# Reordering of the mixer's attention, memory key/value and conformer-moment work on ScalarE, VectorE and TensorE, with matching signal lists

A Trainium2 kernel in raw Bass, reviewed for correctness before it was run.

## The reference

~~~python
import jax, jax.numpy as jnp
from jax import lax
import numpy as np
D_MODEL = 1024
BATCH = 1
SEQ = 256
DEPTH = 2
ATT_HEADS = 4
D_ATT = D_MODEL // 2
ATT_DV = D_ATT // ATT_HEADS
ATT_DK = ATT_DV // 2
CC_CH = D_MODEL // 4
CC_GROUPS = 4
CC_K = 31
SC_CH = D_MODEL // 4
SC_K = 3
D_MIX = D_ATT + CC_CH + SC_CH
Q_COLS = ATT_HEADS * 2 * ATT_DK
K_COLS = ATT_HEADS * 2 * ATT_DK
V_COLS = ATT_HEADS * ATT_DV
CC_COLS = 2 * CC_CH
SC_COLS = 3 * SC_CH
D_IN = Q_COLS + K_COLS + V_COLS + CC_COLS + SC_COLS
D_FF = ((8 * D_MODEL // 3 + 255) // 256) * 256
MEM_LEN = 256
XA_HEADS = 4
XA_HD = D_MODEL // XA_HEADS
Q_BLOCK = 128
EPS = 1e-6
kernel_name = "hymba_style_diffattn_conformer_shortconv_hybrid"
def rms_norm(x, g):
    xf = x.astype(jnp.float32)
    y = xf * lax.rsqrt(jnp.mean(xf * xf, axis=-1, keepdims=True) + EPS)
    return (y * g.astype(jnp.float32)).astype(x.dtype)
def layer_norm(x, g, b):
    xf = x.astype(jnp.float32)
    mu = jnp.mean(xf, axis=-1, keepdims=True)
    var = jnp.mean(jnp.square(xf - mu), axis=-1, keepdims=True)
    y = (xf - mu) * lax.rsqrt(var + EPS)
    return (y * g.astype(jnp.float32) + b.astype(jnp.float32)).astype(x.dtype)
def swiglu(h, w_gate, w_up, w_down):
    return (jax.nn.silu(h @ w_gate) * (h @ w_up)) @ w_down
def causal_depthwise_conv(u, w):
    k_w, c = w.shape
    return lax.conv_general_dilated(
        u, w[:, None, :].astype(u.dtype), window_strides=(1,), padding=[(k_w - 1, 0)],
        dimension_numbers=("NWC", "WIO", "NWC"), feature_group_count=c)
def diff_attention(q, k, v, lam, slopes):
    b, t = q.shape[0], q.shape[1]
    n_blocks = t // Q_BLOCK
    kpos = jnp.arange(t)
    scale = ATT_DK ** -0.5
    def block(i):
        start = i * Q_BLOCK
        qb = lax.dynamic_slice_in_dim(q, start, Q_BLOCK, axis=1)
        s = jnp.einsum("bqhcd,bkhcd->bhcqk", qb, k).astype(jnp.float32) * scale
        dist = (start + jnp.arange(Q_BLOCK))[:, None] - kpos[None, :]
        bias = -slopes[:, None, None] * dist.astype(jnp.float32)[None]
        s = jnp.where((dist >= 0)[None, None, None], s + bias[None, :, None], -jnp.inf)
        p = jax.nn.softmax(s, axis=-1)
        a = p[:, :, 0] - lam * p[:, :, 1]
        return jnp.einsum("bhqk,bkhd->bqhd", a.astype(v.dtype), v)
    out = lax.map(block, jnp.arange(n_blocks))
    return jnp.moveaxis(out, 0, 1).reshape(b, t, ATT_HEADS, ATT_DV)
def setup_inputs(seed: int = 0) -> dict:
    key = jax.random.key(seed)
    ks = iter(jax.random.split(key, 40))
    def nrm(shape, scale):
        return jax.random.normal(next(ks), shape, jnp.float32) * scale
    def gain(shape):
        return 1.0 + nrm(shape, 0.02)
    L, D, F = DEPTH, D_MODEL, D_FF
    return {
        "x": nrm((BATCH, SEQ, D), 1.0),
        "mem": nrm((BATCH, MEM_LEN, D), 1.0),
        "ffn1_norm": gain((L, D)),
        "ffn1_w_gate": nrm((L, D, F), D ** -0.5),
        "ffn1_w_up": nrm((L, D, F), D ** -0.5),
        "ffn1_w_down": nrm((L, F, D), F ** -0.5),
        "mix_norm": gain((L, D)),
        "w_in": nrm((L, D, D_IN), D ** -0.5),
        "lam_q1": nrm((L, ATT_DK), 0.1),
        "lam_k1": nrm((L, ATT_DK), 0.1),
        "lam_q2": nrm((L, ATT_DK), 0.1),
        "lam_k2": nrm((L, ATT_DK), 0.1),
        "diff_subln": gain((L, ATT_DV)),
        "cc_dw": nrm((L, CC_K, CC_CH), CC_K ** -0.5),
        "cc_dw_b": nrm((L, CC_CH), 0.01),
        "cc_ln_g": gain((L, CC_CH)),
        "cc_ln_b": nrm((L, CC_CH), 0.01),
        "sc_dw": nrm((L, SC_K, SC_CH), SC_K ** -0.5),
        "w_out": nrm((L, D_MIX, D), D_MIX ** -0.5),
        "xa_norm": gain((L, D)),
        "mem_norm": gain((L, D)),
        "xa_wq": nrm((L, D, XA_HEADS * XA_HD), D ** -0.5),
        "xa_wkv": nrm((L, D, 2 * XA_HEADS * XA_HD), D ** -0.5),
        "xa_wo": nrm((L, XA_HEADS * XA_HD, D), D ** -0.5),
        "ffn2_norm": gain((L, D)),
        "ffn2_w_gate": nrm((L, D, F), D ** -0.5),
        "ffn2_w_up": nrm((L, D, F), D ** -0.5),
        "ffn2_w_down": nrm((L, F, D), F ** -0.5),
        "final_norm": gain((D,)),
    }
def reference(x, mem, ffn1_norm, ffn1_w_gate, ffn1_w_up, ffn1_w_down, mix_norm, w_in,
              lam_q1, lam_k1, lam_q2, lam_k2, diff_subln, cc_dw, cc_dw_b, cc_ln_g, cc_ln_b,
              sc_dw, w_out, xa_norm, mem_norm, xa_wq, xa_wkv, xa_wo, ffn2_norm, ffn2_w_gate,
              ffn2_w_up, ffn2_w_down, final_norm):
    b, t, _ = x.shape
    slopes = 2.0 ** (-8.0 * jnp.arange(1, ATT_HEADS + 1, dtype=jnp.float32) / ATT_HEADS)
    for l in range(DEPTH):
        x = x + 0.5 * swiglu(rms_norm(x, ffn1_norm[l]), ffn1_w_gate[l], ffn1_w_up[l], ffn1_w_down[l])
        z = rms_norm(x, mix_norm[l]) @ w_in[l]
        zq, zk, zv, zc, zs = jnp.split(
            z, np.cumsum([Q_COLS, K_COLS, V_COLS, CC_COLS])[:].tolist(), axis=-1)
        lam_init = 0.8 - 0.6 * float(np.exp(-0.3 * l))
        lam = (jnp.exp(jnp.sum(lam_q1[l].astype(jnp.float32) * lam_k1[l].astype(jnp.float32)))
               - jnp.exp(jnp.sum(lam_q2[l].astype(jnp.float32) * lam_k2[l].astype(jnp.float32)))
               + lam_init)
        q = zq.reshape(b, t, ATT_HEADS, 2, ATT_DK)
        k = zk.reshape(b, t, ATT_HEADS, 2, ATT_DK)
        v = zv.reshape(b, t, ATT_HEADS, ATT_DV)
        o_att = diff_attention(q, k, v, lam, slopes)
        o_att = (rms_norm(o_att, diff_subln[l]) * (1.0 - lam_init)).reshape(b, t, D_ATT)
        ca, cg = jnp.split(zc, 2, axis=-1)
        u = ca * jax.nn.sigmoid(cg)
        u = causal_depthwise_conv(u, cc_dw[l]) + cc_dw_b[l]
        o_cc = jax.nn.silu(layer_norm(u, cc_ln_g[l], cc_ln_b[l]))
        gb, gc, hs = jnp.split(zs, 3, axis=-1)
        o_sc = gb * causal_depthwise_conv(gc * hs, sc_dw[l])
        x = x + jnp.concatenate([o_att, o_cc, o_sc], axis=-1) @ w_out[l]
        hq = (rms_norm(x, xa_norm[l]) @ xa_wq[l]).reshape(b, t, XA_HEADS, XA_HD)
        kv = rms_norm(mem, mem_norm[l]) @ xa_wkv[l]
        mk, mv = jnp.split(kv.reshape(b, MEM_LEN, 2, XA_HEADS, XA_HD), 2, axis=2)
        mk, mv = mk[:, :, 0], mv[:, :, 0]
        s = jnp.einsum("bqhd,bmhd->bhqm", hq, mk).astype(jnp.float32) * (XA_HD ** -0.5)
        p = jax.nn.softmax(s, axis=-1).astype(mv.dtype)
        o = jnp.einsum("bhqm,bmhd->bqhd", p, mv).reshape(b, t, XA_HEADS * XA_HD)
        x = x + o @ xa_wo[l]
        x = x + 0.5 * swiglu(rms_norm(x, ffn2_norm[l]), ffn2_w_gate[l], ffn2_w_up[l], ffn2_w_down[l])
    return rms_norm(x, final_norm)
_drawn_inputs = setup_inputs
def setup_inputs(seed=0):
    import zlib
    import numpy as np
    out = dict(_drawn_inputs(seed))
    spreads = {}
    factors = {'ffn1_norm': 3.739,
     'lam_q1': 3.103,
     'lam_k2': 2.801,
     'diff_subln': 4.854,
     'cc_dw_b': 7.347,
     'cc_ln_g': 6.607,
     'cc_ln_b': 8.0,
     'xa_norm': 8.0,
     'mem_norm': 8.0,
     'ffn2_norm': 6.05,
     'final_norm': 2.745}
    for name, (base, spread) in spreads.items():
        noise = np.random.default_rng([zlib.crc32(name.encode()), seed]).standard_normal(out[name].shape)
        drawn = base * np.exp(spread * noise) if base else spread * noise
        out[name] = __import__('jax').numpy.asarray(drawn.astype(out[name].dtype))
    for name, factor in factors.items():
        out[name] = (out[name] * factor).astype(out[name].dtype)
    return out
~~~

## The kernel before

This version passed the check below.

Parts that the change does not touch are left out, as marked.

~~~python
from contextlib import ExitStack
import concourse.bass as bass
from concourse import mybir
F32 = mybir.dt.float32
F32R = mybir.dt.float32r
BF16 = mybir.dt.bfloat16
ALU = mybir.AluOpType
ACT = mybir.ActivationFunctionType
AX_X = mybir.AxisListType.X
P = 128
EPS = 1e-6
NORMS = ("ffn1_norm", "mix_norm", "xa_norm", "ffn2_norm", "mem_norm")
D, T, L, F = 1024, 256, 2, 2816
HEADS, DK, DV = 4, 64, 128
CC, KC, KS = 256, 31, 3
XH, XD = 4, 256
KD = D // P
TT = T // P
N = 512
CF = P
STEPS = F // CF
LAST = STEPS - 1
BLOCK = 2048
RING = 3 * BLOCK
LOADS = 16
SLOTS_H = 4
OUT_ORDER = (3, 2, 0, 1)
AHEAD = 0
PIECES = ((0, 4),)
FFN_BLOCKS = 3 * STEPS
MIDDLE = 11 + 8 + 4 + 4 + 4
NB = 2 * FFN_BLOCKS + MIDDLE
NIN, NKV, NOUT, NQ, NO = 13, 8, 4, 6, 4
X_PARTS = ((0, 1), (1, 2), (2, 4), (4, 6), (6, 8))
# ... lines 35 to 64 left out
RING_BLOCKS = [((l,) + name, width) for l in range(L) for name, width in layer_blocks(l)]
INDEX = {name: i for i, (name, width) in enumerate(RING_BLOCKS)}
# ... lines 67 to 75 left out
PLACE, BEFORE = ring_places()
LINE = 64
SHIFT = 16
GROUP = 1024
RING_APART = RING + LINE * (RING // GROUP)
# ... lines 81 to 104 left out
PLACE_HI, PLACE_LO = places(hi_is_shifted), places(lo_is_shifted)
TRANSFERS = [2 if (name[1] == "q" and name[2] >= 4) or (name[1] == "in" and name[2] in (7, 8, 9, 10)) or (
# ... lines 107 to 109 left out
A_PAIR = (1, 0, 2, 3)
A_CC, A_SC, A_ATT = 0, 2, 4
C_GAIN = 0
C_SUB = C_GAIN + 8 * len(NORMS)
C_CCW = C_SUB + 1
C_CCB = C_CCW + 2 * KC
C_LNG = C_CCB + 2
C_LNB = C_LNG + 2
C_SCW = C_LNB + 2
C_LAM = C_SCW + 2 * KS
C_INIT = C_LAM + 4 * DK
C_REST = C_INIT + 1
NPAR = C_REST + 1
K_ID = 0
K_MEAN = K_ID + P
K_DIST = K_MEAN + P
NCONST = K_DIST + TT * T
MASKED = 1e30
# ... lines 128 to 137 left out
def hymba_kernel(nc, x_d, mem_d, memT_d, w_d, par_d, const_d, fin_d, out_d):
    ctx = ExitStack()
    with ctx:
        def sb(name, shape, dt=F32):
            return ctx.enter_context(nc.sbuf_tensor(name, shape, dt))
        def sem(name):
            return ctx.enter_context(nc.semaphore(name))
        def overlay(first, second):
            with nc.sbuf_tensor(*first) as early:
                pass
            return early, ctx.enter_context(nc.sbuf_tensor(*second))
# ... lines 149 to 248 left out
        GG = ctx.enter_context(nc.psum_tensor("G", [P, 4, N], F32))
        G = [GG[:, i, :] for i in range(4)]
        DD = ctx.enter_context(nc.psum_tensor("D", [P, 4, N], F32))
        DB = [DD[:, i, :] for i in range(4)]
# ... lines 253 to 289 left out
        s_gu = sem("gate_up_scaled")
        s_silu = sem("silu_ready")
        s_h = sem("h_ready")
        s_hhi = sem("hT_hi_ready")
        s_hlo = sem("hT_lo_ready")
        s_piece = sem("last_piece_summed")
        s_sqr = sem("last_squares_ready")
        s_bias = sem("last_bias_ready")
        s_root = sem("last_root_ready")
        s_recip = sem("last_rinv_ready")
        s_gained = sem("x_times_final_gain")
        s_fin = [sem(f"final_ready{i}") for i in range(4)]
        s_mhi = sem("mem_hi_ready")
        s_mlo = sem("mem_lo_ready")
        conv_pe = signals("conv_pe", ["tokens", "mean", "var"])
        conv_act = signals("conv_act", ["rsq", "sig", "sc0", "acchi", "schi", "sqhi", "std", "cchi"])
        conv_dve = signals("conv_dve", ["gate", "u", "gb", "s", "sc", "acc", "acclo", "sq", "sclo", "sqlo", "norm", "cclo"])
        att_pe = signals("att_pe", "S0 S1 S2 aT0 pv0 aT1 pv1 aT2 pv2 oT0 oT1".split())
        att_act = signals("att_act", ("q0 q1 k0 tokens k1 dist v elam exp0 kv0 kv1 aT0 exp1 kv2 o0 sso0 kv3 aT1 exp2 on0 kv4 aT2 o1 kv5 "
                                      "oT0 oT1").split())
        att_dve = signals("att_dve", ("lam2 qlo0 qlo1 k0 k1 klo0 klo1 max0 max1 lam a0 kvlo0 kvlo1 max2 a1 kvlo2 a2 kvlo3 kvlo4 "
                                      "sso1 kvlo5 on1 oT0 oT1").split())
        att_pool = signals("att_pool", ["bias", "ro0", "ro1"])
        xa_pe = signals("xa_pe", "q0 S0 S1 pT0 pT1 pv0 S2 pv1 S3 pT2 pT3 pv2 pv3".split())
        xa_act = signals("xa_act", "hq0 hq1 exp0 exp1 hq2 pT0 hq3 pT1 oT0 oT1 exp2 exp3 pT2 pT3 oT2 oT3".split())
        xa_dve = signals("xa_dve", "hf0 hf1 hq0 hq1 max0 p0 max1 p1 hf2 pT0 hf3 hq2 hq3 pT1 oT0 max2 oT1 p2 max3 p3 pT2 pT3 oT2 oT3".split())
        SCALE = DK ** -0.5
        XSCALE = XD ** -0.5
        GROUPS = ((0, 0, 4), (1, 0, 2), (1, 2, 2))
        SLOPES = [2.0 ** (-8.0 * (h + 1) / HEADS) for h in range(HEADS)]
        def part(i):
            return slice(PLACE[i], PLACE[i] + RING_BLOCKS[i][1])
        def part_hi(i):
            return slice(PLACE_HI[i], PLACE_HI[i] + RING_BLOCKS[i][1])
        def part_lo(i):
            return slice(PLACE_LO[i], PLACE_LO[i] + RING_BLOCKS[i][1])
# ... lines 326 to 333 left out
        LAST_STAGES = ("ffn1", "out", "o", "ffn2")
        FACTORS = (0.5, 1.0, 1.0, 0.5)
        ENDS = ((0, 0, N), (0, N, D), (1, 0, N), (1, N, D))
# ... lines 337 to 352 left out
        def banks_freed_by(l, f, c):
            return max(n for n in range(c) if set(banks_of(l, f, n)) & set(banks_of(l, f, c)))
        def gain(norm, k):
            c = C_GAIN + 8 * NORMS.index(norm) + k
            return par[:, c:c + 1]
# ... lines 358 to 365 left out
        STORED = ((0, 0, N), (0, N, D), (1, 0, N), (1, N, D))
# ... lines 367 to 377 left out
        K_BANKS = (DB[2], DB[3], G[0], G[1])
        U, GATE, GB, GC, HS = G[0], G[1], G[2], G[3], DB[0]
        SELF_K = (G[0], G[1])
# ... lines 381 to 384 left out
        HQ = (G[0], G[1], DB[0], DB[2])
        HQ_F = (u_sb, gbT, accs, acc)
        def factor(q):
            return std if q % 4 == 2 else rinv_bc
        XA_S = G
        XA_PT = (G[2], G[3], G[0], G[1])
        XA_O = G
        S_BANKS = (DD[:, 0:2, :], GG[:, 0:2, :], GG[:, 2:4, :])
        Q_BANKS = (DB[1], DB[2])
        AT, PV = DB[0], DB[1]
        MEAN, VAR = G[2], G[3]
# ... lines 396 to 521 left out
        def _(act):
            A = nc.scalar.activation
# ... lines 524 to 657 left out
            def mixer(l):
# ... lines 659 to 667 left out
                act.wait_ge(s_rbc, 4 * l + 2)
                A(rinv_sq[:, :], rinv_bc[:, :], ACT.Square).then_inc(conv_act.sem, conv_act.one("rsq"))
                act.wait_ge(conv_dve.sem, conv_dve.at(l, "gate"))
                A(sig[:, :, :], sig[:, :, :], ACT.Sigmoid).then_inc(conv_act.sem, conv_act.one("sig"))
                split(l, "in", 6)
                split(l, "in", 7)
                split(l, "in", 8)
                act.wait_ge(conv_dve.sem, conv_dve.at(l, "s"))
                for c in range(2):
                    last = A(accs[:, c, :], s_pad[:, c, 0:T], ACT.Copy, scale=col(C_SCW + c * KS))
                last.then_inc(conv_act.sem, conv_act.one("sc0"))
                split(l, "in", 9)
                q_hi(0)
# ... lines 681 to 683 left out
                def self_k_hi(ch):
                    act.wait_ge(att_dve.sem, att_dve.at(l, f"k{ch}"))
                    A(qk_hi[:, HEADS + 2 * ch:HEADS + 2 * ch + 2, :], k_sb[:, 2 * ch:2 * ch + 2, :], ACT.Copy
                      ).then_inc(att_act.sem, att_act.one(f"k{ch}"))
                self_k_hi(0)
                split(l, "in", 12)
                act.wait_ge(conv_pe.sem, conv_pe.at(l, "tokens"))
                if l == 0:
                    A(rmem_bc[:, :], DB[3][:, 0:T], ACT.Copy).then_inc(s_mrbc, 1)
                A(rinv[:, :].rearrange("p (t c) -> p t c", c=1), DB[3][:, T:].rearrange("p (t c) -> p t c", t=TT)[:, :, 0:1],
                  ACT.Copy).then_inc(att_act.sem, att_act.one("tokens"))
                self_k_hi(1)
                split(l, "kv", 0)
# ... lines 697 to 699 left out
                for g, (t, h0, n) in enumerate(GROUPS):
                    W = P * (t + 1)
                    for i in range(n):
                        last = A(s_groups[g][:, 0, i * W:(i + 1) * W], const[:, K_DIST + t * T:K_DIST + t * T + W], ACT.Copy,
                                 scale=qslopes[:, t, h0 + i:h0 + i + 1])
                last.then_inc(att_act.sem, att_act.one("dist"))
                split(l, "kv", 1)
                act.wait_ge(s_blk, INDEX[l, "in", 0] + 13)
                for t in range(TT):
                    last = A(v_sb[:, t, :], G[2 + t][:, :], ACT.Copy, scale=rinv[:, t:t + 1])
                last.then_inc(att_act.sem, att_act.one("v"))
                act.wait_ge(att_dve.sem, att_dve.at(l, "lam2"))
                A(elam[:, :], lam2[:, :], ACT.Exp).then_inc(att_act.sem, att_act.one("elam"))
                act.wait_ge(s_rmem, 1)
                def exp(g):
                    t, _, n = GROUPS[g]
                    W = P * (t + 1)
                    act.wait_ge(att_dve.sem, att_dve.at(l, f"max{g}"))
                    if g:
                        act.wait_ge(att_pe.sem, att_pe.at(l, f"aT{g - 1}"))
                    for c in range(2):
                        for i in range(n):
                            w = slice(i * W, (i + 1) * W)
                            at = slice(c * n + i, c * n + i + 1)
                            last = A(e_pair[:, c, w], s_groups[g][:, c, w], ACT.Exp, bias=nmx[:, g, at],
                                     accum_out=den[:, at])
                    last.then_inc(att_act.sem, att_act.one(f"exp{g}"))
                def aT_copy(g):
                    act.wait_ge(att_pe.sem, att_pe.at(l, f"aT{g}"))
                    A(probT[:, :, :], AT[:, :].rearrange("p (k t) -> p k t", k=4), ACT.Copy
                      ).then_inc(att_act.sem, att_act.one(f"aT{g}"))
                def o_copy(t):
                    act.wait_ge(att_pe.sem, att_pe.at(l, ("pv0", "pv2")[t]))
                    for h in range(HEADS):
                        last = A(o_sb[:, h, :], PV[:, h * DV:(h + 1) * DV], ACT.Copy, scale=rsum[:, t, h:h + 1])
                    last.then_inc(att_act.sem, att_act.one(f"o{t}"))
                def k_hi(i):
                    act.wait_ge(s_blk, INDEX[l, "kv", 0] + i + 1)
                    A(kx_hi[:, 2 * i:2 * i + 2, :], pair(K_BANKS[i]), ACT.Copy
                      ).then_inc(att_act.sem, att_act.one(f"kv{i}"))
                def v_hi(ch):
                    act.wait_ge(s_blk, INDEX[l, "kv", 0] + 2 * ch + 2)
                    for b in range(2):
                        last = A(vx_hi[:, b, (ch - 2) * N:(ch - 1) * N], kv_banks(ch)[b][:, :], ACT.Copy,
                                 scale=rmem[:, b:b + 1])
                    last.then_inc(att_act.sem, att_act.one(f"kv{ch + 2}"))
                split(l, "kv", 2)
                exp(0)
                k_hi(0)
                split(l, "kv", 3)
                k_hi(1)
                aT_copy(0)
                exp(1)
                split(l, "kv", 4)
                k_hi(2)
                o_copy(0)
                act.drain()
                for h in range(HEADS):
                    last = A(on_sb[:, 0, h, :], o_sb[:, h, :], ACT.Square, accum_out=sso[:, 0, h:h + 1])
                last.then_inc(att_act.sem, att_act.one("sso0"))
                split(l, "kv", 5)
                k_hi(3)
                aT_copy(1)
                exp(2)
                act.wait_ge(conv_dve.sem, conv_dve.at(l, "acc"))
                A(a_hi[:, A_ATT, :], halves_sum[:, 0, :], ACT.Copy).then_inc(conv_act.sem, conv_act.one("acchi"))
                split(l, "kv", 6)
                act.wait_ge(att_pool.sem, att_pool.at(l, "ro0"))
                for h in range(HEADS):
                    last = A(on_sb[:, 0, h, :], o_sb[:, h, :], ACT.Copy, scale=ro[:, 0, h:h + 1])
                last.then_inc(att_act.sem, att_act.one("on0"))
                split(l, "kv", 7)
                act.wait_ge(conv_dve.sem, conv_dve.at(l, "sc"))
                A(a_hi[:, A_SC:A_SC + 2, :], accs[:, :, :], ACT.Copy).then_inc(conv_act.sem, conv_act.one("schi"))
                act.wait_ge(conv_dve.sem, conv_dve.at(l, "sq"))
                A(a_hi[:, A_ATT + 2, :], halves_sum[:, 1, :], ACT.Copy).then_inc(conv_act.sem, conv_act.one("sqhi"))
                v_hi(2)
                aT_copy(2)
                split(l, "out", 0)
                act.wait_ge(conv_pe.sem, conv_pe.at(l, "var"))
                A(std[:, :], VAR[:, 0:T], ACT.Sqrt, bias=eps[:, 0:1]).then_inc(conv_act.sem, conv_act.one("std"))
                split(l, "out", 1)
                o_copy(1)
                act.wait_ge(conv_dve.sem, conv_dve.at(l, "norm"))
                for c in range(2):
                    A(sq[:, c, :], acc[:, c, :], ACT.Silu, scale=col(C_LNG + c), bias=col(C_LNB + c))
                act.drain()
                A(a_hi[:, A_CC:A_CC + 2, :], sq[:, :, :], ACT.Copy).then_inc(conv_act.sem, conv_act.one("cchi"))
                v_hi(3)
                def o_hi(t):
                    act.wait_ge(att_pe.sem, att_pe.at(l, f"oT{t}"))
                    A(a_hi[:, A_ATT:, tok(t)], G[2 + t][:, :].rearrange("p (h t) -> p h t", h=HEADS), ACT.Copy,
                      scale=gsub[:, 0:1]).then_inc(att_act.sem, att_act.one(f"oT{t}"))
# ... lines 793 to 800 left out
            def cross(l):
# ... lines 802 to 806 left out
                def hq_hi_part(h):
                    act.wait_ge(xa_dve.sem, xa_dve.at(l, f"hf{h}"))
                    A(hq_hi[:, 2 * h:2 * h + 2, :], HQ_F[h][:, :, :], ACT.Copy).then_inc(xa_act.sem, xa_act.one(f"hq{h}"))
                def exp(h):
                    act.wait_ge(xa_dve.sem, xa_dve.at(l, f"max{h}"))
                    for t in range(TT):
                        last = A(e_sb[:, h % 2, t, :], s_sb[:, t, 0:T], ACT.Exp, bias=nmx[:, 0, 2 * (h % 2) + t:2 * (h % 2) + t + 1],
                                 accum_out=den[:, 2 * (h % 2) + t:2 * (h % 2) + t + 1])
                    last.then_inc(xa_act.sem, xa_act.one(f"exp{h}"))
                def pT_hi(h):
                    act.wait_ge(xa_pe.sem, xa_pe.at(l, f"pT{h}"))
                    A(p_hi[:, 2 * (h % 2):2 * (h % 2) + 2, :], pair(XA_PT[h]), ACT.Copy
                      ).then_inc(xa_act.sem, xa_act.one(f"pT{h}"))
                def oT_hi(h):
                    act.wait_ge(xa_pe.sem, xa_pe.at(l, f"pv{h}"))
                    A(a_hi[:, 2 * h:2 * h + 2, :], pair(XA_O[h]), ACT.Copy).then_inc(xa_act.sem, xa_act.one(f"oT{h}"))
                hq_hi_part(0)
                hq_hi_part(1)
# ... lines 825 to 858 left out
            def scaled(i):
                t, lo, hi = STORED[i]
                act.wait_ge(s_recip, t + 1)
                act.wait_ge(s_gained, t + 1)
                A(y[:, t, lo:hi], y[:, t, lo:hi], ACT.Copy, scale=rinv[:, t:t + 1]).then_inc(s_fin[i], 1)
            for p, (t, lo, hi) in enumerate(ENDS):
                act.drain()
# ... lines 866 to 879 left out
        def _(dve):
            V = nc.vector
# ... lines 882 to 887 left out
            def low_part(q, k):
                dve.wait_ge(s_ahi, 8 * q + k + 1)
                V.scalar_tensor_tensor(a_lo[:, k, :], x[:, k, :] if q else first_x(k), gain(NORMS[q % 4], k),
                                       a_hi[:, k, :].bitcast(F32), ALU.mult, ALU.subtract).then_inc(s_alo, 1)
            def x_update(q, j):
                if j < 3:
# ... lines 894 to 1046 left out
            def mixer(l):
# ... lines 1048 to 1082 left out
                def short_conv():
# ... lines 1084 to 1089 left out
                    V.tensor_tensor(accs[:, :, :], accs[:, :, :], gbT[:, :, :], ALU.mult
                                    ).then_inc(conv_dve.sem, conv_dve.one("sc"))
                def q_lo(ch):
                    dve.wait_ge(att_act.sem, att_act.at(l, f"q{ch}"))
                    h = slice(2 * ch, 2 * ch + 2)
                    V.tensor_tensor(qk_lo[:, h, :], pair(Q_BANKS[ch]), qk_hi[:, h, :].bitcast(F32), ALU.subtract
                                    ).then_inc(att_dve.sem, att_dve.one(f"qlo{ch}"))
                def k_scaled(ch):
                    dve.wait_ge(s_blk, INDEX[l, "in", 0] + 10 + ch)
                    V.tensor_tensor(k_sb[:, 2 * ch:2 * ch + 2, :], pair(SELF_K[ch]), twice(rinv_bc), ALU.mult
                                    ).then_inc(att_dve.sem, att_dve.one(f"k{ch}"))
                def k_lo(ch):
                    dve.wait_ge(att_act.sem, att_act.at(l, f"k{ch}"))
                    h = slice(HEADS + 2 * ch, HEADS + 2 * ch + 2)
                    V.tensor_tensor(qk_lo[:, h, :], k_sb[:, 2 * ch:2 * ch + 2, :], qk_hi[:, h, :].bitcast(F32), ALU.subtract
                                    ).then_inc(att_dve.sem, att_dve.one(f"klo{ch}"))
                taps(range(0, 2))
                split(l, "in", 6)
# ... lines 1108 to 1110 left out
                V.tensor_tensor(gbT[:, :, :], pair(GB), twice(rinv_bc), ALU.mult)
                dve.wait_ge(conv_act.sem, conv_act.at(l, "rsq"))
                V.tensor_tensor(gch[:, :, :], pair(GC), twice(rinv_sq), ALU.mult
                                ).then_inc(conv_dve.sem, conv_dve.one("gb"))
                taps(range(4, 7))
                dve.wait_ge(s_blk, INDEX[l, "in", 0] + 7)
                V.tensor_tensor(s_pad[:, :, KS - 1:], pair(HS), gch[:, :, :], ALU.mult
                                ).then_inc(conv_dve.sem, conv_dve.one("s"))
                split(l, "in", 8)
                taps(range(7, 8))
# ... lines 1121 to 1137 left out
                split(l, "kv", 1)
                def kx_lo_part(i):
                    dve.wait_ge(att_act.sem, att_act.at(l, f"kv{i}"))
                    k = slice(2 * i, 2 * i + 2)
                    V.tensor_tensor(kx_lo[:, k, :], pair(K_BANKS[i]), kx_hi[:, k, :].bitcast(F32), ALU.subtract
                                    ).then_inc(att_dve.sem, att_dve.one(f"kvlo{i}"))
                def vx_lo_part(ch):
                    dve.wait_ge(att_act.sem, att_act.at(l, f"kv{ch + 2}"))
                    for b in range(2):
                        w = slice((ch - 2) * N, (ch - 1) * N)
                        last = V.scalar_tensor_tensor(vx_lo[:, b, w], kv_banks(ch)[b][:, :], rmem[:, b:b + 1],
                                                      vx_hi[:, b, w].bitcast(F32), ALU.mult, ALU.subtract)
                    last.then_inc(att_dve.sem, att_dve.one(f"kvlo{ch + 2}"))
                def scores(g):
                    t, h0, n = GROUPS[g]
                    W = P * (t + 1)
                    dve.wait_ge(att_pe.sem, att_pe.at(l, f"S{g}"))
                    if g == 0:
                        dve.wait_ge(att_pool.sem, att_pool.at(l, "bias"))
                        dve.wait_ge(att_act.sem, att_act.at(l, "dist"))
                    for c in (1, 0):
                        for i in range(n):
# ... lines 1160 to 1164 left out
                    V.tensor_scalar(nmx[:, g, 0:2 * n], nmx[:, g, 0:2 * n], -1.0, None, ALU.mult
                                    ).then_inc(att_dve.sem, att_dve.one(f"max{g}"))
                def combine(g):
                    t, h0, n = GROUPS[g]
                    W = P * (t + 1)
                    dve.wait_ge(att_act.sem, att_act.at(l, f"exp{g}"))
                    V.reciprocal(rden[:, 0:n], den[:, n:2 * n])
                    V.reciprocal(rsum[:, t, h0:h0 + n], den[:, 0:n])
# ... lines 1173 to 1175 left out
                    for i in range(n):
                        w = slice(i * W, (i + 1) * W)
                        last = V.scalar_tensor_tensor(e_pair[:, 0, w], e_pair[:, 1, w], rden[:, i:i + 1],
                                                      e_pair[:, 0, w], ALU.mult, ALU.subtract)
                    last.then_inc(att_dve.sem, att_dve.one(f"a{g}"))
                def o_squares(t):
                    dve.wait_ge(att_act.sem, att_act.at(l, f"o{t}"))
                    for h in range(HEADS):
                        last = V.scalar_tensor_tensor(on_sb[:, t, h, :], o_sb[:, h, :], 1.0, o_sb[:, h, :],
                                                      ALU.mult, ALU.mult, accum_out=sso[:, t, h:h + 1])
                    last.then_inc(att_dve.sem, att_dve.one(f"sso{t}"))
                def o_norm(t):
                    dve.wait_ge(att_pool.sem, att_pool.at(l, f"ro{t}"))
                    for h in range(HEADS):
                        last = V.tensor_scalar(on_sb[:, t, h, :], o_sb[:, h, :], ro[:, t, h:h + 1], None, ALU.mult)
                    last.then_inc(att_dve.sem, att_dve.one(f"on{t}"))
                scores(0)
                scores(1)
                dve.wait_ge(att_act.sem, att_act.at(l, "elam"))
                V.scalar_tensor_tensor(lam[:, :], elam[:, 0:1], col(C_INIT), elam[:, 1:2], ALU.add, ALU.subtract
                                       ).then_inc(att_dve.sem, att_dve.one("lam"))
                taps(range(22, 24))
                combine(0)
                kx_lo_part(0)
                split(l, "kv", 2)
                split(l, "kv", 3)
                kx_lo_part(1)
                scores(2)
                combine(1)
                split(l, "kv", 4)
                kx_lo_part(2)
                taps(range(24, 26))
                split(l, "kv", 5)
                taps(range(26, 31))
                V.tensor_tensor(acc[:, :, :], acc[:, :, :], acc2[:, :, :], ALU.add)
                dve.drain()
                V.tensor_tensor(halves_sum[:, 0, :], acc[:, 0, :], acc[:, 1, :], ALU.add
                                ).then_inc(conv_dve.sem, conv_dve.one("acc"))
                combine(2)
                dve.wait_ge(conv_act.sem, conv_act.at(l, "acchi"))
                V.tensor_tensor(a_lo[:, A_ATT, :], halves_sum[:, 0, :], a_hi[:, A_ATT, :].bitcast(F32),
                                ALU.subtract).then_inc(conv_dve.sem, conv_dve.one("acclo"))
                kx_lo_part(3)
                split(l, "kv", 6)
                dve.wait_ge(conv_pe.sem, conv_pe.at(l, "mean"))
                for c in range(2):
                    V.tensor_tensor(acc[:, c, :], acc[:, c, :], MEAN[:, 0:T], ALU.subtract)
                dve.drain()
                V.tensor_tensor(sq[:, :, :], acc[:, :, :], acc[:, :, :], ALU.mult)
                dve.drain()
                V.tensor_tensor(halves_sum[:, 1, :], sq[:, 0, :], sq[:, 1, :], ALU.add
                                ).then_inc(conv_dve.sem, conv_dve.one("sq"))
                dve.wait_ge(conv_act.sem, conv_act.at(l, "schi"))
                V.tensor_tensor(a_lo[:, A_SC:A_SC + 2, :], accs[:, :, :], a_hi[:, A_SC:A_SC + 2, :].bitcast(F32),
                                ALU.subtract).then_inc(conv_dve.sem, conv_dve.one("sclo"))
                dve.wait_ge(conv_act.sem, conv_act.at(l, "sqhi"))
                V.tensor_tensor(a_lo[:, A_ATT + 2, :], halves_sum[:, 1, :], a_hi[:, A_ATT + 2, :].bitcast(F32),
                                ALU.subtract).then_inc(conv_dve.sem, conv_dve.one("sqlo"))
                split(l, "kv", 7)
                vx_lo_part(2)
                split(l, "out", 0)
                dve.wait_ge(conv_act.sem, conv_act.at(l, "std"))
                V.reciprocal(std[:, :], std[:, :])
                dve.drain()
                for c in range(2):
                    last = V.tensor_tensor(acc[:, c, :], acc[:, c, :], std[:, :], ALU.mult)
                last.then_inc(conv_dve.sem, conv_dve.one("norm"))
                split(l, "out", 1)
                o_squares(1)
                vx_lo_part(3)
                dve.wait_ge(conv_act.sem, conv_act.at(l, "cchi"))
                V.tensor_tensor(a_lo[:, A_CC:A_CC + 2, :], sq[:, :, :],
                                a_hi[:, A_CC:A_CC + 2, :].bitcast(F32), ALU.subtract
                                ).then_inc(conv_dve.sem, conv_dve.one("cclo"))
                o_norm(1)
                def o_lo(t):
                    dve.wait_ge(att_act.sem, att_act.at(l, f"oT{t}"))
                    V.scalar_tensor_tensor(a_lo[:, A_ATT:, tok(t)], G[2 + t][:, :].rearrange("p (h t) -> p h t", h=HEADS),
                                           gsub[:, 0:1], a_hi[:, A_ATT:, tok(t)].bitcast(F32), ALU.mult, ALU.subtract
                                           ).then_inc(att_dve.sem, att_dve.one(f"oT{t}"))
                split(l, "out", 2)
                o_lo(0)
# ... lines 1258 to 1264 left out
            def cross(l):
# ... lines 1266 to 1269 left out
                def hq_scaled(h):
                    if h == 0:
                        dve.wait_ge(xa_pe.sem, xa_pe.at(l, "q0"))
                    else:
                        dve.wait_ge(s_blk, INDEX[l, "q", 0] + 3 + h)
# ... lines 1275 to 1289 left out
                def normalise(h):
                    dve.wait_ge(xa_act.sem, xa_act.at(l, f"exp{h}"))
                    V.reciprocal(rden[:, 0:2], den[:, 2 * (h % 2):2 * (h % 2) + 2])
                    dve.drain()
# ... lines 1294 to 1343 left out
            V.memset(xs[:, :], XSCALE)
            V.memset(acc[:, 0, 0:P], 0.0).then_inc(s_zero, 1)
            dve.wait_ge(s_init, 1)
            for l in range(L):
# ... lines 1348 to 1379 left out
        def _(pe):
            M = nc.tensor.matmul
            TR = nc.tensor.transpose
# ... lines 1383 to 1702 left out
            def mixer(l):
                first_blocks(l, 4 * l + 1)
                def tokens():
                    if l == 0:
                        pe.wait_ge(s_rmem, 1)
                        for t in range(TT):
                            TR(DB[3][:, tok(t)], rmem[:, t:t + 1].to_broadcast([P, P]), ident)
                    for t in range(TT):
                        last = TR(DB[3][:, T + t * P:T + (t + 1) * P], rinv_bc[:, tok(t)], ident)
                    last.then_inc(conv_pe.sem, conv_pe.one("tokens"))
                four_columns(INDEX[l, "in", 4], (GB, GC), range(4))
                four_columns(INDEX[l, "in", 5], (GB, GC), range(4, 8))
                def head_pair(i, bank):
                    whi, wlo = weights(INDEX[l, "in", i])
                    head_columns(a_hi, a_lo, whi, wlo, bank, range(KD), T).then_inc(s_blk, 1)
                head_pair(6, HS)
                pe.wait_ge(conv_act.sem, conv_act.at(l, "rsq"))
                head_pair(7, Q_BANKS[0])
                head_pair(8, Q_BANKS[1])
                pe.wait_ge(conv_dve.sem, conv_dve.at(l, "u"))
                head_pair(9, SELF_K[0])
                head_pair(10, SELF_K[1])
                tokens()
                pe.wait_ge(conv_dve.sem, conv_dve.at(l, "gb"))
                wide(l, "in", 11, a_hi, a_lo, G[2:4], range(4))
                wide(l, "in", 12, a_hi, a_lo, G[2:4], range(4, 8))
                PRODUCTS = ((qk_hi, qk_hi), (qk_hi, qk_lo), (qk_lo, qk_hi))
                def S(g):
                    t, h0, n = GROUPS[g]
                    W = P * (t + 1)
# ... lines 1733 to 1740 left out
                    last.then_inc(att_pe.sem, att_pe.one(f"S{g}"))
                def aT(g):
                    t, _, n = GROUPS[g]
                    pe.wait_ge(att_dve.sem, att_dve.at(l, f"a{g}"))
                    for k in range(n * (t + 1)):
                        last = TR(AT[:, k * P:(k + 1) * P], e_pair[:, 0, k * P:(k + 1) * P], ident)
                    last.then_inc(att_pe.sem, att_pe.one(f"aT{g}"))
                def pv(g):
                    t, h0, n = GROUPS[g]
                    pe.wait_ge(att_act.sem, att_act.at(l, f"aT{g}"))
                    if g == 1:
                        pe.wait_ge(att_act.sem, att_act.at(l, "o0"))
                    for i in range(n):
                        d = slice((h0 + i) * DV, (h0 + i + 1) * DV)
                        for k in range(t + 1):
                            last = M(PV[:, d], probT[:, i * (t + 1) + k, :], v_sb[:, k, d], start=k == 0, stop=k == t)
                    last.then_inc(att_pe.sem, att_pe.one(f"pv{g}"))
                pe.wait_ge(conv_dve.sem, conv_dve.at(l, "s"))
                pe.wait_ge(att_dve.sem, att_dve.at(l, "klo1"))
                S(0)
                S(1)
                S(2)
                pe.wait_ge(s_mlo, KD * (l + 1))
                def moment(event, k, bank):
                    pe.wait_ge(conv_dve.sem, conv_dve.at(l, {"mean": "acclo", "var": "sqlo"}[event]))
                    M(bank[:, 0:T], mean_r[:, :], a_hi[:, k, :], start=True, stop=False)
                    M(bank[:, 0:T], mean_r[:, :], a_lo[:, k, :], start=False, stop=True
                      ).then_inc(conv_pe.sem, conv_pe.one(event))
                BETWEEN = {5: lambda: moment("mean", A_ATT, MEAN), 6: lambda: moment("var", A_ATT + 2, VAR)}
                def kv(i):
                    if i == 2:
                        pe.wait_ge(att_dve.sem, att_dve.at(l, "max1"))
                    if i in (4, 6):
                        pe.wait_ge(att_dve.sem, att_dve.at(l, f"kvlo{i // 2 - 1}" if i == 4 else "kvlo3"))
                    if i == 1:
                        pe.wait_ge(att_act.sem, att_act.at(l, "tokens"))
                    if i == 2:
                        head_columns_high_first(m_hi, m_lo, INDEX[l, "kv", i], K_BANKS[i]).then_inc(s_blk, 1)
                        return
                    if i < 4:
                        whi, wlo = weights(INDEX[l, "kv", i])
                        head_columns(m_hi, m_lo, whi, wlo, K_BANKS[i], range(KD), T).then_inc(s_blk, 1)
                        return
                    wide(l, "kv", i, m_hi, m_lo, kv_banks(i // 2), range(4 * (i % 2), 4 * (i % 2) + 4),
                         between=BETWEEN.get(i), at_end=begin_out if i == 7 else None)
                def begin_out():
                    pe.wait_ge(conv_dve.sem, conv_dve.at(l, "sclo"))
                    pe.wait_ge(att_act.sem, att_act.at(l, "o1"))
                    whi, _ = weights(INDEX[l, "out", 0])
                    high_channel_products(0, a_hi, a_lo, whi, 0, 2 * A_PAIR[0], True)
                kv(0)
                kv(1)
                aT(0)
                kv(2)
                pv(0)
                kv(3)
                aT(1)
                kv(4)
                pv(1)
                kv(5)
                aT(2)
                kv(6)
                pv(2)
                kv(7)
                def out(i, between=None):
                    k = 2 * A_PAIR[i]
                    down(l, "out", i, a_hi, a_lo, (k, k + 1), False, between=between)
                def columns_free():
                    pe.wait_ge(att_dve.sem, att_dve.at(l, "kvlo4"))
                def o_transposes(t):
                    norms = (att_act, att_dve)[t]
                    pe.wait_ge(norms.sem, norms.at(l, f"on{t}"))
                    for h in range(HEADS):
                        last = TR(G[2 + t][:, h * P:(h + 1) * P], on_sb[:, t, h, :], ident)
                    last.then_inc(att_pe.sem, att_pe.one(f"oT{t}"))
                k = 2 * A_PAIR[0]
                first_down(l, "out", 0, a_hi, a_lo, (k, k + 1), columns_free, begun=True)
                o_transposes(0)
                pe.wait_ge(conv_dve.sem, conv_dve.at(l, "cclo"))
                out(1, between=lambda: o_transposes(1))
                pe.wait_ge(att_dve.sem, att_dve.at(l, "oT1"))
                out(2)
                k = 2 * A_PAIR[3]
                last_down(4 * l + 1, a_hi, a_lo, (k, k + 1))
            def cross(l):
                pe.wait_ge(att_dve.sem, att_dve.at(l, "kvlo5"))
                first_queries(l, 4 * l + 2)
                def S(h):
# ... lines 1829 to 1836 left out
                def pT(h, tiles=range(TT)):
# ... lines 1838 to 1844 left out
                    if tiles[-1] == TT - 1:
                        last.then_inc(xa_pe.sem, xa_pe.one(f"pT{h}"))
                def pv(h):
                    pe.wait_ge(xa_dve.sem, xa_dve.at(l, f"pT{h}"))
                    for d in range(2):
                        out = XA_O[h][:, d * T:(d + 1) * T]
                        w = slice((2 * h + d) * P, (2 * h + d + 1) * P)
                        for k in range(2):
# ... lines 1853 to 1855 left out
                            last = M(out, vx_lo[:, k, w], p_hi[:, p, :], start=False, stop=(d, k) == (1, 1))
                    last.then_inc(xa_pe.sem, xa_pe.one(f"pv{h}"))
                def o(h, between=None, midway=None):
                    pe.wait_ge(xa_dve.sem, xa_dve.at(l, f"oT{h}"))
# ... lines 1860 to 1884 left out
def kernel(**inputs):
# ... lines 1886 to 1965 left out
    args = [nc.dram_tensor(k, v.shape, F32, kind="ExternalInput").ap() for k, v in arrays.items()]
    out = nc.dram_tensor("out_dram", (T, D), F32, kind="ExternalOutput").ap()
# ... lines 1968 to 1971 left out
~~~

## The change

The mixer overlaps self-attention, the cross-attention key/value projection and the convolution branch's layer norm. The change issues the four key blocks back to back on TensorE and has ScalarE and VectorE split and evacuate them earlier. The attention groups' transposes and products move later, some of them inside kv6. The event lists are permuted to follow the new program order, so that named waits still resolve to the right counts and the engines spend less time waiting on each other.

~~~diff
--- before.py
+++ after.py
@@ -301,14 +301,14 @@
         s_fin = [sem(f"final_ready{i}") for i in range(4)]
         s_mhi = sem("mem_hi_ready")
         s_mlo = sem("mem_lo_ready")
         conv_pe = signals("conv_pe", ["tokens", "mean", "var"])
-        conv_act = signals("conv_act", ["rsq", "sig", "sc0", "acchi", "schi", "sqhi", "std", "cchi"])
-        conv_dve = signals("conv_dve", ["gate", "u", "gb", "s", "sc", "acc", "acclo", "sq", "sclo", "sqlo", "norm", "cclo"])
+        conv_act = signals("conv_act", ["rsq", "sig", "sc0", "acchi", "sqhi", "schi", "std", "cchi"])
+        conv_dve = signals("conv_dve", ["gate", "u", "gb", "s", "sc", "acc", "acclo", "sq", "sqlo", "sclo", "norm", "cclo"])
         att_pe = signals("att_pe", "S0 S1 S2 aT0 pv0 aT1 pv1 aT2 pv2 oT0 oT1".split())
-        att_act = signals("att_act", ("q0 q1 k0 tokens k1 dist v elam exp0 kv0 kv1 aT0 exp1 kv2 o0 sso0 kv3 aT1 exp2 on0 kv4 aT2 o1 kv5 "
+        att_act = signals("att_act", ("q0 q1 k0 tokens k1 dist v elam exp0 kv0 kv1 kv2 kv3 aT0 exp1 exp2 aT1 o0 sso0 aT2 kv4 on0 o1 kv5 "
                                       "oT0 oT1").split())
-        att_dve = signals("att_dve", ("lam2 qlo0 qlo1 k0 k1 klo0 klo1 max0 max1 lam a0 kvlo0 kvlo1 max2 a1 kvlo2 a2 kvlo3 kvlo4 "
+        att_dve = signals("att_dve", ("lam2 qlo0 qlo1 k0 k1 klo0 klo1 max0 max1 lam a0 kvlo0 max2 kvlo1 kvlo2 a1 kvlo3 a2 kvlo4 "
                                       "sso1 kvlo5 on1 oT0 oT1").split())
         att_pool = signals("att_pool", ["bias", "ro0", "ro1"])
         xa_pe = signals("xa_pe", "q0 S0 S1 pT0 pT1 pv0 S2 pv1 S3 pT2 pT3 pv2 pv3".split())
         xa_act = signals("xa_act", "hq0 hq1 exp0 exp1 hq2 pT0 hq3 pT1 oT0 oT1 exp2 exp3 pT2 pT3 oT2 oT3".split())
@@ -747,35 +747,35 @@
                 exp(0)
                 k_hi(0)
                 split(l, "kv", 3)
                 k_hi(1)
+                split(l, "kv", 4)
+                k_hi(2)
+                split(l, "kv", 5)
+                k_hi(3)
                 aT_copy(0)
                 exp(1)
-                split(l, "kv", 4)
-                k_hi(2)
+                split(l, "kv", 6)
+                act.wait_ge(conv_dve.sem, conv_dve.at(l, "acc"))
+                A(a_hi[:, A_ATT, :], halves_sum[:, 0, :], ACT.Copy).then_inc(conv_act.sem, conv_act.one("acchi"))
+                exp(2)
+                aT_copy(1)
                 o_copy(0)
                 act.drain()
                 for h in range(HEADS):
                     last = A(on_sb[:, 0, h, :], o_sb[:, h, :], ACT.Square, accum_out=sso[:, 0, h:h + 1])
                 last.then_inc(att_act.sem, att_act.one("sso0"))
-                split(l, "kv", 5)
-                k_hi(3)
-                aT_copy(1)
-                exp(2)
-                act.wait_ge(conv_dve.sem, conv_dve.at(l, "acc"))
-                A(a_hi[:, A_ATT, :], halves_sum[:, 0, :], ACT.Copy).then_inc(conv_act.sem, conv_act.one("acchi"))
-                split(l, "kv", 6)
+                act.wait_ge(conv_dve.sem, conv_dve.at(l, "sq"))
+                A(a_hi[:, A_ATT + 2, :], halves_sum[:, 1, :], ACT.Copy).then_inc(conv_act.sem, conv_act.one("sqhi"))
+                split(l, "kv", 7)
+                aT_copy(2)
+                act.wait_ge(conv_dve.sem, conv_dve.at(l, "sc"))
+                A(a_hi[:, A_SC:A_SC + 2, :], accs[:, :, :], ACT.Copy).then_inc(conv_act.sem, conv_act.one("schi"))
+                v_hi(2)
                 act.wait_ge(att_pool.sem, att_pool.at(l, "ro0"))
                 for h in range(HEADS):
                     last = A(on_sb[:, 0, h, :], o_sb[:, h, :], ACT.Copy, scale=ro[:, 0, h:h + 1])
                 last.then_inc(att_act.sem, att_act.one("on0"))
-                split(l, "kv", 7)
-                act.wait_ge(conv_dve.sem, conv_dve.at(l, "sc"))
-                A(a_hi[:, A_SC:A_SC + 2, :], accs[:, :, :], ACT.Copy).then_inc(conv_act.sem, conv_act.one("schi"))
-                act.wait_ge(conv_dve.sem, conv_dve.at(l, "sq"))
-                A(a_hi[:, A_ATT + 2, :], halves_sum[:, 1, :], ACT.Copy).then_inc(conv_act.sem, conv_act.one("sqhi"))
-                v_hi(2)
-                aT_copy(2)
                 split(l, "out", 0)
                 act.wait_ge(conv_pe.sem, conv_pe.at(l, "var"))
                 A(std[:, :], VAR[:, 0:T], ACT.Sqrt, bias=eps[:, 0:1]).then_inc(conv_act.sem, conv_act.one("std"))
                 split(l, "out", 1)
@@ -1195,28 +1195,28 @@
                 V.scalar_tensor_tensor(lam[:, :], elam[:, 0:1], col(C_INIT), elam[:, 1:2], ALU.add, ALU.subtract
                                        ).then_inc(att_dve.sem, att_dve.one("lam"))
                 taps(range(22, 24))
                 combine(0)
+                split(l, "kv", 2)
                 kx_lo_part(0)
-                split(l, "kv", 2)
+                scores(2)
                 split(l, "kv", 3)
                 kx_lo_part(1)
-                scores(2)
-                combine(1)
+                taps(range(24, 26))
                 split(l, "kv", 4)
                 kx_lo_part(2)
-                taps(range(24, 26))
+                taps(range(26, 29))
                 split(l, "kv", 5)
-                taps(range(26, 31))
+                combine(1)
+                taps(range(29, 31))
                 V.tensor_tensor(acc[:, :, :], acc[:, :, :], acc2[:, :, :], ALU.add)
                 dve.drain()
                 V.tensor_tensor(halves_sum[:, 0, :], acc[:, 0, :], acc[:, 1, :], ALU.add
                                 ).then_inc(conv_dve.sem, conv_dve.one("acc"))
-                combine(2)
+                kx_lo_part(3)
                 dve.wait_ge(conv_act.sem, conv_act.at(l, "acchi"))
                 V.tensor_tensor(a_lo[:, A_ATT, :], halves_sum[:, 0, :], a_hi[:, A_ATT, :].bitcast(F32),
                                 ALU.subtract).then_inc(conv_dve.sem, conv_dve.one("acclo"))
-                kx_lo_part(3)
                 split(l, "kv", 6)
                 dve.wait_ge(conv_pe.sem, conv_pe.at(l, "mean"))
                 for c in range(2):
                     V.tensor_tensor(acc[:, c, :], acc[:, c, :], MEAN[:, 0:T], ALU.subtract)
@@ -1224,14 +1224,15 @@
                 V.tensor_tensor(sq[:, :, :], acc[:, :, :], acc[:, :, :], ALU.mult)
                 dve.drain()
                 V.tensor_tensor(halves_sum[:, 1, :], sq[:, 0, :], sq[:, 1, :], ALU.add
                                 ).then_inc(conv_dve.sem, conv_dve.one("sq"))
+                combine(2)
+                dve.wait_ge(conv_act.sem, conv_act.at(l, "sqhi"))
+                V.tensor_tensor(a_lo[:, A_ATT + 2, :], halves_sum[:, 1, :], a_hi[:, A_ATT + 2, :].bitcast(F32),
+                                ALU.subtract).then_inc(conv_dve.sem, conv_dve.one("sqlo"))
                 dve.wait_ge(conv_act.sem, conv_act.at(l, "schi"))
                 V.tensor_tensor(a_lo[:, A_SC:A_SC + 2, :], accs[:, :, :], a_hi[:, A_SC:A_SC + 2, :].bitcast(F32),
                                 ALU.subtract).then_inc(conv_dve.sem, conv_dve.one("sclo"))
-                dve.wait_ge(conv_act.sem, conv_act.at(l, "sqhi"))
-                V.tensor_tensor(a_lo[:, A_ATT + 2, :], halves_sum[:, 1, :], a_hi[:, A_ATT + 2, :].bitcast(F32),
-                                ALU.subtract).then_inc(conv_dve.sem, conv_dve.one("sqlo"))
                 split(l, "kv", 7)
                 vx_lo_part(2)
                 split(l, "out", 0)
                 dve.wait_ge(conv_act.sem, conv_act.at(l, "std"))
@@ -1765,9 +1766,10 @@
                     pe.wait_ge(conv_dve.sem, conv_dve.at(l, {"mean": "acclo", "var": "sqlo"}[event]))
                     M(bank[:, 0:T], mean_r[:, :], a_hi[:, k, :], start=True, stop=False)
                     M(bank[:, 0:T], mean_r[:, :], a_lo[:, k, :], start=False, stop=True
                       ).then_inc(conv_pe.sem, conv_pe.one(event))
-                BETWEEN = {5: lambda: moment("mean", A_ATT, MEAN), 6: lambda: moment("var", A_ATT + 2, VAR)}
+                BETWEEN = {5: lambda: moment("mean", A_ATT, MEAN),
+                           6: lambda: (pv(1), aT(2), moment("var", A_ATT + 2, VAR))}
                 def kv(i):
                     if i == 2:
                         pe.wait_ge(att_dve.sem, att_dve.at(l, "max1"))
                     if i in (4, 6):
@@ -1789,17 +1791,15 @@
                     whi, _ = weights(INDEX[l, "out", 0])
                     high_channel_products(0, a_hi, a_lo, whi, 0, 2 * A_PAIR[0], True)
                 kv(0)
                 kv(1)
+                kv(2)
+                kv(3)
                 aT(0)
-                kv(2)
+                kv(4)
                 pv(0)
-                kv(3)
                 aT(1)
-                kv(4)
-                pv(1)
                 kv(5)
-                aT(2)
                 kv(6)
                 pv(2)
                 kv(7)
                 def out(i, between=None):
~~~

## The check

The check is the build for the chip, then a run in the instruction-level simulator with its race detector on. The run must end, and the outputs must be finite and agree with the reference within bounds. The ways it can end:

A. it passes
B. a data race: two accesses to the same memory (SBUF, PSUM or DRAM) that nothing orders, a PSUM bank conflict among them
C. a semaphore race: a wait that different increments can meet, or an increment or clear that is not ordered with a wait and can change what the wait sees
D. deadlock or hang: instructions wait on each other for ever, whether the build finds the cycle, the simulator stops, or the run times out
E. NaN or inf turns up in an output or on the way
F. wrong values: finite, but they differ from the reference by more than the check allows
G. a read of memory that was never written or still holds another tile's data, or an access out of bounds
H. the build refuses the kernel: no space, an operand or instruction that the hardware rules do not allow, or a check of the builder such as low-precision accumulation
I. the chip stops the program with an error

## The review, before the run

**Event counts.** Each `signals` semaphore is a per-engine counter read through `at(l, name)`, so list order must equal program order.
- ScalarE now issues exp0 kv0 kv1 kv2 kv3 aT0 exp1 exp2 aT1 o0 sso0 aT2 kv4 on0 o1 kv5. This equals the new `att_act` list.
- Its conv events run acchi, sqhi, schi, std, cchi, as listed.
- VectorE issues a0 kvlo0 max2 kvlo1 kvlo2 a1 kvlo3 a2 kvlo4 sso1 kvlo5 on1, and acc acclo sq sqlo sclo norm cclo. Both match.
- TensorE issues aT0 pv0 aT1 pv1 aT2 pv2, with pv1 and aT2 now inside kv6. `att_pe` is unchanged and still right; mean then var also holds.
- The number of events per layer is unchanged, so the second layer's offsets hold.

**Deadlock**, the first risk of such a reorder:
- ScalarE reaches `k_hi(3)` before `aT_copy(0)`. TensorE runs kv0 to kv3 before `aT(0)`, needing max1, tokens and the splits. VectorE's split of kv3 follows `scores(2)`, whose S2 was issued earlier.
- `acchi` now precedes `exp(2)`. It needs acc, which follows `combine(1)`, which needs exp1. That is already issued.
- `exp(2)` needs aT1, which needs a1, kv4 and pv0. kv4 needs kvlo1, and pv0 needs aT0. All come earlier.
- `sqhi` needs sq, then mean inside kv5, then acclo, then acchi. No step leads back.
- In kv6, pv1 needs aT1 and o0, aT2 needs a2, and var needs sqlo. VectorE runs `combine(2)` and sqlo before it waits for schi, which needs ScalarE past `aT_copy(2)`. Placing `combine(2)` ahead of sclo is what keeps this acyclic.
- `begin_out` needs sclo and o1. o1 needs pv2, which needs aT2, and ScalarE's splits before it need only kv5 and kv6.
- With a ring of three blocks, splits of kv4, kv5, kv6 and kv7 need kv1, kv2, kv3 and kv4 finished. TensorE reaches each of these without needing the split in question.

**PSUM.**
- AT (`DB[0]`): aT1 follows pv0, which waits for the copy aT0. aT2 follows pv1, which waits for aT1.
- PV (`DB[1]`): pv1 waits for o0, and `o_copy(1)` waits for pv2.
- `G[0]`, `G[1]`: kv2 and kv3 follow max1. kv6 waits for kvlo3, which now precedes a2 but still follows kvlo2 and both `k_hi` reads.
- `DB[2]`, `DB[3]`: kv4 waits for kvlo1.
- MEAN and VAR (`G[2]`, `G[3]`): `scores(2)` comes before acclo on VectorE, so its reads are over. Later transposes into these banks follow sclo and on1, hence the MEAN and VAR reads.
- The work placed between kv6's products uses `DB[0]`, `DB[1]` and `G[3]`. The open kv6 group should sit in `G[0:2]`, so no start flag clears its bits.

**SBUF reuse.**
- `e_pair` and `den`: `exp(2)` waits for aT1, which implies a1 and so that `combine(1)` has read both.
- `probT`: `aT_copy(1)` waits for aT1, issued after pv0. `aT_copy(2)` waits for aT2, issued after pv1.
- `o_sb`: on0 moves later but still precedes `o_copy(1)` on ScalarE.
- `halves_sum` read by acclo and sqlo, and `accs` read by sclo, are ordered by the round trip through ScalarE's wait and increment.
- `a_hi` channels 4 and 6 are rewritten after ScalarE waited for the last input block.
- Taps 24 to 30 run in the same order, split 2, 3, 2. Odd-sized runs already existed, and the run before the final add still ends at tap 30.

**Numerics.** No arithmetic, shape or dtype changes. Accumulation order within each sum is the same.

**Least trust.** The allocations behind `s_groups`, `sq`, `kx_hi` and `kx_lo` are not shown. `k_hi(2)`, `k_hi(3)` and `kx_lo_part(2)` now come before exp1 has been consumed, and the `sq` write comes before `combine(2)`. If a score group shared memory with one of these, values would break or a race would be reported. The visible code gives no sign of such sharing. The unseen body of `wide` is the other assumption: it must call `between` once, as the existing moments already require.

A 84%, B 6%, C 1%, D 4%, E 1%, F 2%, G 1%, H 1%, I 0%.

Forecast: A

## The result

The version failed with a data race.

~~~text
RaceCondition: Single-core race (core 0)
WRITE(gch) without proper synchronization with prior op READ(gch) which is Activation instruction #224, but this WRITE is only synchronized with Activation instructions through #220.
Prior Instruction I-1159 : ACT Activation wait:S[att_pool]>=2 out=[dt.float32@on_sb_set:[[1024, 128], [1, 128]]] in=[dt.float32@gch_set:[[512, 128], [1, 128]], 0, dt.float32@ro_set:[[8, 128], [1, 1]], 0] func=ActivationFunctionType.Copy 
Current Instruction I-1172 : ACT Activation wait:S[att_pe]>=9 out=[dt.float32@gch_set:[[512, 128], [1, 128]]] in=[dt.float32@D_set+512:[[2048, 128], [1, 128]], 0, dt.float32@rsum_set+4:[[8, 128], [1, 1]], 0] func=ActivationFunctionType.Copy 
~~~

## The repair

A later version passed the same check. Against the failing version:

~~~diff
--- before.py
+++ after.py
@@ -773,18 +773,19 @@
                 v_hi(2)
                 act.wait_ge(att_pool.sem, att_pool.at(l, "ro0"))
                 for h in range(HEADS):
                     last = A(on_sb[:, 0, h, :], o_sb[:, h, :], ACT.Copy, scale=ro[:, 0, h:h + 1])
                 last.then_inc(att_act.sem, att_act.one("on0"))
                 split(l, "out", 0)
                 act.wait_ge(conv_pe.sem, conv_pe.at(l, "var"))
                 A(std[:, :], VAR[:, 0:T], ACT.Sqrt, bias=eps[:, 0:1]).then_inc(conv_act.sem, conv_act.one("std"))
                 split(l, "out", 1)
+                act.drain()
                 o_copy(1)
                 act.wait_ge(conv_dve.sem, conv_dve.at(l, "norm"))
                 for c in range(2):
                     A(sq[:, c, :], acc[:, c, :], ACT.Silu, scale=col(C_LNG + c), bias=col(C_LNB + c))
                 act.drain()
                 A(a_hi[:, A_CC:A_CC + 2, :], sq[:, :, :], ACT.Copy).then_inc(conv_act.sem, conv_act.one("cchi"))
                 v_hi(3)
                 def o_hi(t):
                     act.wait_ge(att_pe.sem, att_pe.at(l, f"oT{t}"))
~~~

## Why

**The fault.** Two ScalarE instructions use the same memory. The "on0" copies read `o_sb`; `o_copy(1)` overwrites it. After the change no semaphore path orders the second behind the first.

**Reading the message.**
- I-1159 waits `S[att_pool]>=2`. In `["bias", "ro0", "ro1"]`, ro0 is second. The instruction writes `on_sb_set`, takes `ro_set` without an offset as its scale, and reads `gch_set`. It is the `h = 0` copy of on0 in layer 0.
- I-1172 waits `S[att_pe]>=9`. Counting S0 S1 S2 aT0 pv0 aT1 pv1 aT2 pv2 puts pv2 ninth. The instruction reads `D_set+512`, which is `DB[1]`, the bank `PV`, with `rsum_set+4`. It is `o_copy(1)`, `h = 0`, in the same layer.
- `o_sb` therefore lies in memory that the tool calls `gch_set`. The allocation is left out. The race does not depend on the name, since both lines name `o_sb` in the source.

**Why the order held before.** `o_copy(1)` waits for pv2. On TensorE, `pv(2)` waits `att_act.at(l, f"aT{g}")`, here aT2. The old `att_act` list ran `... exp2 on0 kv4 aT2 o1 kv5 ...`, with on0 as event 20 and aT2 as event 22. Reaching aT2's count required on0's increment, so waiting for pv2 also proved that the on0 reads were done. The two instructions were ordered by way of TensorE.

**Why it is lost.** The change moves `aT_copy(2)` ahead of on0. The new list reads `sso0 aT2 kv4 on0 o1`, so aT2 is event 20 and on0 is event 22. TensorE may finish pv2 knowing only that ScalarE has reached aT2. Counting activations back from #224 (on0, `h = 0`) gives two for `v_hi(2)` (#223, #222), one for schi (#221), then `aT_copy(2)` at #220. That is the tool's "only synchronized with Activation instructions through #220", if only activations are numbered.

The other visible ScalarE wait between the two, on "var", leads back through sqlo to sqhi, which is issued before `aT_copy(2)`. The old program issued sqhi after on0, so, if ScalarE instructions finish in issue order as the tool's "through #220" assumes, this wait was a second path via TensorE, and the change removes it too. The bodies of `split` are left out, but by the message they add nothing past #220.

**The repair.** It adds one line, `act.drain()`, before `o_copy(1)`. The Trainium skill's page "PSUM — Partial Sum Buffer" says a drain waits for the engine to go fully idle. All four on0 reads, and the activations between, are thus finished before the first write to `o_sb`. This supplies the missing order and does not merely hide the report. The repaired version passes with every reordering kept.

A wait on `att_act` for on0 at the same place should supply the same order (not run). So should moving `aT_copy(2)` back behind on0, with the list permuted to match (not run), though pv2 would then wait for on0 again.

**What has nothing to do with it.** The moves of kv2 and kv3, `pv(1)` and `aT(2)` inside kv6, the VectorE reorder and the sqlo/sclo swap stay unchanged in the passing version. The permuted signal lists match program order and are not miscounted. The fault is in what aT2's count now implies.

**Not settled.** The runs do not show whether the simulated values were wrong, since the checker stopped first. Only the `h = 0` pair was reported. The other three heads have the same pattern, and the one drain covers them too.

## On a chip

Harm looks unlikely but is not excluded. The Trainium skill's PSUM page calls the ScalarE queue strict FIFO, and the code puts at least the `std` activation and three other activations between each head's on0 read and the write over it. No page or run shown measures a write after a read on ScalarE without a wait, so the guarantee is missing even if the timing happens to hold.

## The review in hindsight

The review forecast A and gave B 6%. The step that went wrong is "`o_sb`: on0 moves later but still precedes `o_copy(1)` on ScalarE." It took issue order on one engine as enough to separate a read from a later write of the same buffer.

The printed code argues against that. It puts `act.drain()` between `o_copy(0)` and the squares that read `o_sb`, and another between the Silu writes to `sq` and the copy that reads them, all on ScalarE. Both guard a read after a write, but they show that issue order alone was not relied on there. No such line is printed before `o_copy(1)`, so the order had to come through waits, such as its wait on pv2.

The review had the needed links: it wrote "o1 needs pv2, which needs aT2" and copied out the new list with aT2 before on0. It used them to check the counts and to look for a cycle. Asking what pv2's arrival proves about ScalarE gives aT2 and everything before it; on0 had just moved from before aT2 to after it.

The check of the lists against program order and the search for a deadlock agree with the repaired version, which keeps all of that.

## What to carry to other kernels

When events on one engine change places, list every wait on another engine that named one of them and ask which earlier work it used to prove complete. A buffer that one ScalarE activation reads and a later one overwrites from another buffer needs a wait or a drain that covers the read; here, in the printed code, that order had come through waits on TensorE. Matching the signal list to program order shows that the counts are right, not that each count still covers the same work.
